# A change to a kernel

A Trainium2 kernel in Tile. Each change is traced through the code before it is run; then its result is given, and at the end why.

## The inputs

From the reference program:

~~~python
D_MODEL = 1024
BATCH = 1
SEQ = 512
DEPTH = 2
HEAD_DIM = 64
A_HEADS = 4
DILATED_PATTERNS = ((128, 1), (512, 4), (2048, 16))
WIN_BLOCK = 64
B_HEADS = 8
MLA_Q_LORA = 384
MLA_KV_LORA = 256
MLA_NOPE = 64
MLA_ROPE = 32
MLA_V = 64
ROPE_THETA = 10000.0
C_HEADS = 4
DIFF_QK = 32
DIFF_V = 64
D_FF = 2816
QUERY_BLOCK = 128
EPS = 1e-6
NEG_INF = -1e30
A_COLS = 3 * A_HEADS * HEAD_DIM
B_COLS = MLA_Q_LORA + MLA_KV_LORA + MLA_ROPE
C_COLS = 2 * (C_HEADS * 2 * DIFF_QK) + C_HEADS * DIFF_V
N_IN = A_COLS + B_COLS + C_COLS
D_MIX = A_HEADS * HEAD_DIM + B_HEADS * MLA_V + C_HEADS * DIFF_V
kernel_name = "hybrid_dilated_mla_diff_macaron_encoder"
_drawn_inputs = setup_inputs
def setup_inputs(seed: int = 0) -> dict:
    key = jax.random.key(seed)
    ks = iter(jax.random.split(key, 32))
    f32 = jnp.float32
    def dense(shape, fan_in):
        return jax.random.normal(next(ks), shape, f32) * (fan_in ** -0.5)
    def gain(shape):
        return 1.0 + 0.02 * jax.random.normal(next(ks), shape, f32)
    return {
        "x": jax.random.normal(next(ks), (BATCH, SEQ, D_MODEL), f32),
        "positions": jnp.broadcast_to(jnp.arange(SEQ, dtype=jnp.int32), (BATCH, SEQ)),
        "ffn1_norm": gain((DEPTH, D_MODEL)),
        "ffn1_w_gate": dense((DEPTH, D_MODEL, D_FF), D_MODEL),
        "ffn1_w_up": dense((DEPTH, D_MODEL, D_FF), D_MODEL),
        "ffn1_w_down": dense((DEPTH, D_FF, D_MODEL), D_FF),
        "mix_norm": gain((DEPTH, D_MODEL)),
        "w_in": dense((DEPTH, D_MODEL, N_IN), D_MODEL),
        "mla_q_norm": gain((DEPTH, MLA_Q_LORA)),
        "mla_w_uq": dense((DEPTH, MLA_Q_LORA, B_HEADS * (MLA_NOPE + MLA_ROPE)), MLA_Q_LORA),
        "mla_kv_norm": gain((DEPTH, MLA_KV_LORA)),
        "mla_w_ukv": dense((DEPTH, MLA_KV_LORA, B_HEADS * (MLA_NOPE + MLA_V)), MLA_KV_LORA),
        "diff_lambda_q1": 0.1 * jax.random.normal(next(ks), (DEPTH, DIFF_QK), f32),
        "diff_lambda_k1": 0.1 * jax.random.normal(next(ks), (DEPTH, DIFF_QK), f32),
        "diff_lambda_q2": 0.1 * jax.random.normal(next(ks), (DEPTH, DIFF_QK), f32),
        "diff_lambda_k2": 0.1 * jax.random.normal(next(ks), (DEPTH, DIFF_QK), f32),
        "diff_head_norm": gain((DEPTH, DIFF_V)),
        "w_out": dense((DEPTH, D_MIX, D_MODEL), D_MIX),
        "ffn2_norm": gain((DEPTH, D_MODEL)),
        "ffn2_w_gate": dense((DEPTH, D_MODEL, D_FF), D_MODEL),
        "ffn2_w_up": dense((DEPTH, D_MODEL, D_FF), D_MODEL),
        "ffn2_w_down": dense((DEPTH, D_FF, D_MODEL), D_FF),
        "final_norm": gain((D_MODEL,)),
    }
def setup_inputs(seed=0):
    import zlib
    import numpy as np
    out = dict(_drawn_inputs(seed))
    spreads = {}
    factors = {'ffn1_norm': 4.17,
     'mix_norm': 2.944,
     'mla_q_norm': 8.0,
     'mla_kv_norm': 8.0,
     'diff_lambda_k2': 4.032,
     'diff_head_norm': 5.375,
     'ffn2_norm': 5.408,
     'final_norm': 2.741}
    for name, (base, spread) in spreads.items():
        noise = np.random.default_rng([zlib.crc32(name.encode()), seed]).standard_normal(out[name].shape)
        drawn = base * np.exp(spread * noise) if base else spread * noise
        out[name] = __import__('jax').numpy.asarray(drawn.astype(out[name].dtype))
    for name, factor in factors.items():
        out[name] = (out[name] * factor).astype(out[name].dtype)
    return out
~~~

## The kernel

This version passes the check below. Parts that the changes do not touch are left out, as marked.

~~~python
import heapq
import math
from contextlib import ExitStack
from functools import partial
import numpy as np
import concourse.bass as bass
import concourse.tile as tile
from concourse import mybir
F32 = mybir.dt.float32
F32R = mybir.dt.float32r
I32 = mybir.dt.int32
AF = mybir.ActivationFunctionType
ALU = mybir.AluOpType
AX = mybir.AxisListType
P = 128
D = 1024
S = 512
DEPTH = 2
DFF = 2816
# ... lines 20 to 26 stand in the diff
CUT = 288
A_SLOPE = [2.0 ** -(2 * i + 1) for i in range(4)]
C_SLOPE = [2.0 ** -(2 * i + 2) for i in range(4)]
BIG = 3.0e38
G_F1, G_MIX, G_F2, G_FIN, G_Q, G_KV, G_DH = 0, 16, 32, 48, 56, 62, 66
NG = 68
C_ID, C_BONES, C_ONES, C_INV, C_SGN, C_CSC, C_ASC = 0, 128, 256, 384, 385, 386, 388
NCONST = 390
class Base:
    def __init__(self, pool, shape, dtype, name, n):
        self.pool, self.shape, self.dtype, self.name, self.n = pool, list(shape), dtype, name, n
        self.log = []
        self.users = 0
        self.tile = self.place = None
class View:
    def __init__(self, base, box, shape, cuts, plain=True):
        self.base, self.box, self.shape, self.cuts, self.plain = base, box, shape, cuts, plain
    def __getitem__(self, idx):
        if not isinstance(idx, tuple):
            idx = (idx,)
        box, shape = list(self.box), []
        dim = 0
        for d, n in enumerate(self.shape):
            i = idx[d] if d < len(idx) else slice(None)
            if isinstance(i, int):
                lo, hi = i, i + 1
            else:
                lo, hi, _ = i.indices(n)
                shape.append(len(range(*i.indices(n))))
            if self.plain:
                a = self.dims[d] if hasattr(self, "dims") else d
                box[a] = (box[a][0] + lo, box[a][0] + hi)
        v = View(self.base, box, shape, self.cuts + [lambda t: t[idx]], self.plain)
        if self.plain:
            dims = self.dims if hasattr(self, "dims") else list(range(len(self.shape)))
            v.dims = [a for d, a in enumerate(dims) if not (d < len(idx) and isinstance(idx[d], int))]
            if any(isinstance(i, slice) and i.step not in (None, 1) for i in idx):
                v.plain = False
        return v
    def _same(self, cut, shape=None, plain=None):
        v = View(self.base, self.box, self.shape if shape is None else shape, self.cuts + [cut],
                 self.plain if plain is None else plain)
# ... lines 69 to 71 left out
    def bitcast(self, dt):
        return self._same(lambda t: t.bitcast(dt))
    def rearrange(self, pattern, shape, **kw):
        return self._same(lambda t: t.rearrange(pattern, **kw), shape, False)
    def broadcast_to(self, shape):
        return self._same(lambda t: t.broadcast_to(shape), shape, False)
    def real(self):
        t = self.base.tile
        for c in self.cuts:
            t = c(t)
        return t
    def free(self):
        n = 1
# ... lines 85 to 90 stand in the diff
def overlap(a, b):
    return all(x[0] < y[1] and y[0] < x[1] for x, y in zip(a, b))
class Engine:
    def __init__(self, rec, name, nc_eng):
        self.rec, self.name, self.nc_eng = rec, name, nc_eng
    def __getattr__(self, what):
        fn = getattr(self.nc_eng, what)
        def record(*args, after=(), **kw):
            return self.rec.add(self.name, what, fn, args, kw, after)
        return record
SETS = {AF.Silu: 1, AF.Exp: 2, AF.Ln: 2, AF.Sin: 3}
HOP = {("PE", "ACT"): 140, ("PE", "DVE"): 140, ("ACT", "DVE"): 70, ("DVE", "ACT"): 70, ("ACT", "PE"): 205, ("DVE", "PE"): 200,
       ("POOL", "PE"): 90, ("ACT", "POOL"): 155, ("DVE", "POOL"): 145, ("POOL", "ACT"): 15, ("POOL", "DVE"): 15}
class Recorder:
    def __init__(self, nc, pools, sizes, window):
        self.nc = nc
        self.pools, self.sizes, self.window = pools, sizes, window
        self.ops = []
        self.n = 0
        self.hold = {}
        self.tensor = Engine(self, "PE", nc.tensor)
        self.vector = Engine(self, "DVE", nc.vector)
        self.scalar = Engine(self, "ACT", nc.scalar)
        self.gpsimd = Engine(self, "POOL", nc.gpsimd)
        self.sync = Engine(self, "DMA", nc.sync)
    def tile(self, pool, shape, dtype, name):
        self.n += 1
        b = Base(pool, shape, dtype, f"{name}_{self.n}", self.n)
        return View(b, [(0, s) for s in shape], list(shape), [])
    def cost(self, eng, what, args, kw, out):
        n = out.free() if isinstance(out, View) else 1
        psum = any(isinstance(a, View) and a.base.pool == "psum" for a in args[1:])
# ... lines 123 to 126 left out
        if eng == "DVE":
            if what in ("tensor_copy", "tensor_scalar") and not psum:
# ... lines 129 to 131 left out
            return 65 + 1.05 * n + (64 if any(isinstance(a, View) and a.free() == 1 for a in args[1:]) else 0), 60
        if eng == "ACT":
            if what == "preload_act_table_set":
                return 1283, 0
            t = (55 if psum else 95) + 0.835 * n
# ... lines 137 to 145 stand in the diff
        o.prio, o.hold = o.idx, self.hold
        views = [a for a in list(args) + list(kw.values()) if isinstance(a, View)]
        out = args[0] if args and isinstance(args[0], View) else None
        o.writes = [v for v in (out, kw.get("accum_out")) if v is not None]
        if eng == "DMA" and out is None:
            out = next(iter(views))
        o.reads = [v for v in views if not any(v is w for w in o.writes)] + list(after)
        o.dur, o.lat = self.cost(eng, what, args, kw, out)
        o.func = 2 if what == "preload_act_table_set" else SETS.get(args[2], 0) if what == "activation" else 0
        deps = set()
        for v in o.reads:
            for i, box, w in v.base.log:
                if w and overlap(box, v.box):
                    deps.add(i)
        for v in o.writes:
            for i, box, w in v.base.log:
                if overlap(box, v.box):
                    deps.add(i)
# ... lines 164 to 166 left out
        for v in o.reads:
            v.base.log.append((o.idx, v.box, False))
        for v in o.writes:
            inside = lambda box: all(y[0] <= x[0] and x[1] <= y[1] for x, y in zip(box, v.box))
            v.base.log = [e for e in v.base.log if not inside(e[1])] if v.plain else v.base.log
            v.base.log.append((o.idx, v.box, True))
        o.deps = deps
        self.ops.append(o)
        return o
    def spans(self):
        first, last = {}, {}
# ... lines 178 to 181 left out
        load = {p: np.zeros(len(self.ops) + 1, np.int32) for p in self.sizes}
# ... lines 183 to 187 left out
    def schedule(self):
# ... lines 189 to 192 left out
        for o in ops:
            waits[o.idx] = len(o.deps)
            for i in o.deps:
                outs[i].append(o.idx)
        load, first, last = self.spans()
# ... lines 198 to 200 left out
        left = {}
# ... lines 202 to 205 left out
        done = [False] * len(ops)
        oldest = 0
        table = 0
        order = []
        for o in ops:
            if not waits[o.idx]:
# ... lines 212 to 214 left out
        while nleft:
            while releases and releases[0][0] <= t:
                _, k, pool, n = heapq.heappop(releases)
# ... lines 218 to 299 left out
        return order
    def issue(self):
        for o in self.schedule():
            for b in o.bases.values():
                if b.tile is None:
                    kw = {} if b.place is None else {"tag": f"{b.pool}{b.place}"}
                    b.tile = self.pools[b.pool].tile(b.shape, b.dtype, name=b.name, **kw)
            real = lambda a: a.real() if isinstance(a, View) else a
            o.fn(*[real(a) for a in o.args], **{k: real(a) for k, a in o.kw.items()})
def slowly(steps, n):
    for _ in steps:
        for _ in range(n):
            yield
def finish(steps):
    while True:
# ... lines 315 to 318 left out
class Kern:
    def __init__(self, ctx, tc, io, out):
        self.nc = tc
        self.io = io
        self.out = out
        self.n = 0
        self.nd, self.ba = [], [[] for _ in range(4)]
        self.running = []
    def name(self, s):
        self.n += 1
        return f"{s}_{self.n}"
    def slot(self, s, dt=F32, parts=P):
# ... lines 331 to 341 stand in the diff
        return self.nc.tile("psum", [P, S], F32, s)
    def col(self, s, n=1):
        return self.nc.tile("small", [P, n], F32, s)
    def start(self, steps):
        self.running.append(steps)
    def tick(self):
        for g in list(self.running):
            if next(g, 1):
                self.running.remove(g)
    def ticking(self, steps):
        for _ in steps:
            self.tick()
    def settle(self):
        while self.running:
# ... lines 356 to 367 stand in the diff
    def load_piece(self, n):
# ... lines 369 to 380 stand in the diff
            nc.gpsimd.dma_start(t[:, 1], b[0], accum_op=ALU.add)
        elif kind == "b":
            nc.sync.dma_start(t[:, 1], b[3])
        else:
            nc.sync.dma_start(t[:, 0], b[2])
            nc.gpsimd.dma_start(t[:, 0], b[3], accum_op=ALU.add)
            nc.sync.dma_start(t[:, 1], b[1])
        return t
    def split_piece(self, n):
        nc = self.nc
# ... lines 391 to 419 stand in the diff
        mm = partial(self.nc.tensor.matmul, **kw)
        mm(ps, a[0], b[0], start=first, stop=False)
        mm(ps, a[0], b[1], start=False, stop=False)
        mm(ps, a[1], b[0], start=False, stop=last)
    class Norm:
        pass
    def norm_chunk(self, nm, src, gain, last):
        nc = self.nc
        lo = None
        if gain is not None and nm.fold:
            self.start(self.norm_fold(nm, src, gain, nm.n))
            nm.n += 1
        elif gain is not None:
            lo = self.norm_split(nm, src, gain)
        sq = self.slot("sq")
        nc.scalar.activation(sq, src, AF.Square)
# ... lines 436 to 438 left out
        if nm.acc is None:
            nm.acc = sq
        else:
            nc.gpsimd.tensor_tensor(nm.acc, nm.acc, sq, ALU.add)
# ... lines 443 to 447 left out
    def norm_split(self, nm, src, gain):
        nc = self.nc
        hi, lo = self.pair("xg")
        nc.scalar.activation(hi, src, AF.Copy, scale=gain)
        nm.xg.append((hi, lo))
        return lambda: nc.vector.scalar_tensor_tensor(lo, src, gain, hi.bitcast(F32), ALU.mult, ALU.subtract)
    def norm_fold(self, nm, src, gain, m):
        nc = self.nc
        left, right = slice(0, HS), slice(HS, S)
        g = self.slot("xg")
        nm.xg[m] = g
        nc.scalar.activation(g, src, AF.Copy, scale=gain)
# ... lines 460 to 481 left out
        t, fac, g1 = nm.t[m], nm.fac[m], nm.xg[m]
# ... lines 483 to 493 left out
        nc.scalar.copy(h, t34)
        if not nm.plain:
            nc.vector.tensor_tensor(vl, g, vh.bitcast(F32), ALU.subtract)
        yield
        nc.vector.tensor_tensor(l2, t[:, right], h2.bitcast(F32), ALU.subtract)
        nc.vector.tensor_tensor(l, t34, h.bitcast(F32), ALU.subtract)
        fac["21"], fac["22"] = (vh[:, left], vl[:, left]), (vh[:, right], vl[:, right])
        fac["T3"], fac["T4"] = (h[:, left], l[:, left]), (h[:, right], l[:, right])
    def new_norm(self, dim=D, table=False, fold=False):
        nm = Kern.Norm()
        nm.fold, nm.fac, nm.t, nm.plain, nm.n = fold, {}, {}, None, 0
        nm.xg, nm.acc, nm.r, nm.rc, nm.dim, nm.table = {} if fold else [], None, None, None, dim, table
        return nm
    def rstd_steps(self, acc, ones, dim, parts=P):
        nc = self.nc
        hi, lo = self.pair("ss")
        nc.scalar.copy(hi, acc)
        yield
        nc.vector.scalar_tensor_tensor(lo, acc, EPS * dim / parts, hi.bitcast(F32), ALU.add, ALU.subtract)
        yield
        ps = self.ps("ssq")
        nc.tensor.matmul(ps, ones, hi, start=True, stop=False)
        nc.tensor.matmul(ps, ones, lo, start=False, stop=True)
        yield
        y = self.slot("y")
        nc.scalar.activation(y, ps, AF.Ln, scale=1.0 / dim)
        nc.scalar.activation(y, y, AF.Exp, scale=-0.5)
        yield
        t = self.slot("nt")
        nc.vector.scalar_tensor_tensor(t, y, -0.5, y, ALU.mult, ALU.mult)
        nc.vector.scalar_tensor_tensor(t, ps, 1.0 / dim, t, ALU.mult, ALU.mult)
        r = self.slot("r")
# ... lines 526 to 532 stand in the diff
            yield
            (eng or nc.vector).tensor_tensor(lo, src, hi.bitcast(F32), ALU.subtract)
        else:
            nc.scalar.activation(hi, src, AF.Copy, scale=scale)
            yield
            nc.vector.scalar_tensor_tensor(lo, src, scale, hi.bitcast(F32), ALU.mult, ALU.subtract)
        return hi, lo
    def rcol_steps(self, nm):
        nc = self.nc
        while nm.r is None:
# ... lines 543 to 545 left out
        ps = self.ps("rc")
# ... lines 547 to 551 left out
        nm.rc = c
    def setup(self, blocks):
        nc, io = self.nc, self.io
        warm = self.slot("warm")
        nc.vector.memset(warm, 0.0)
        ps = self.ps("warm")
        for n in (S, S, P):
            nc.tensor.matmul(ps[:, 0:n], warm[:, 0:P], warm[:, 0:n], start=True, stop=True)
        self.gains = nc.tile("keep", [P, NG], F32, "gains")
# ... lines 561 to 573 stand in the diff
            nc.sync.dma_start(x[k], io["xT"][:, k, :])
            if k == 0:
                nc.sync.dma_start(self.gains, io["gains"])
            g = self.gains_cols(G_F1, k)
            xh, xl = self.pair("xg")
            nc.scalar.activation(xh, x[k], AF.Copy, scale=g)
# ... lines 580 to 588 stand in the diff
        self.cst = cst
        rep = nc.tile("keep", [P, 256], F32R, "rep")
        nc.vector.tensor_copy(rep, cst[:, C_BONES:C_BONES + 256])
        self.bones = rep[:, 0:P]
        self.ones = rep[:, P:2 * P]
        for k in range(KD):
            self.start(self.norm_chunk(nm, x[k], None, k == KD - 1))
        def fold():
# ... lines 597 to 599 left out
        self.start(fold())
        return nm
    def setup_angles(self):
        nc, io = self.nc, self.io
        cst = self.cst
        self.posr = nc.tile("keep", [P, S], I32, "posr")
        nc.sync.dma_start(self.posr, io["pos"].partition_broadcast(P))
        self.posc = nc.tile("keep", [P, QC], I32, "posc")
        nc.sync.dma_start(self.posc, io["posc"])
        ang = self.slot("ang")
        nc.vector.tensor_copy(ang, self.posr)
        nc.vector.tensor_scalar(ang, ang, cst[:, C_INV:C_INV + 1], None, ALU.mult)
        kk = self.slot("kk")
        magic = 1.5 * 2.0 ** 23
        nc.vector.tensor_scalar(kk, ang, 1.0 / (2 * math.pi), magic, ALU.mult, ALU.add)
        nc.vector.tensor_scalar(kk, kk, magic, None, ALU.subtract)
        c1 = 6.28125
        c2 = float(np.float32(np.floor((2 * math.pi - c1) * 2.0 ** 21) / 2.0 ** 21))
        c3 = 2 * math.pi - c1 - c2
        for c in (c1, c2, c3):
            nc.vector.scalar_tensor_tensor(ang, kk, -c, ang, ALU.mult, ALU.add)
        lim = 3.1415925
        nc.vector.tensor_scalar(ang, ang, lim, -lim, ALU.min, ALU.max)
        self.sinT = nc.tile("keep", [P, S], F32, "sinT")
        self.cosT = nc.tile("keep", [P, S], F32, "cosT")
# ... lines 625 to 628 left out
        nc.vector.tensor_scalar(self.cosT, kk, -2.0, 1.0, ALU.mult, ALU.add)
    def setup_bias(self, q):
        nc = self.nc
        d, f, nd = self.slot("di", I32), self.slot("df"), self.slot("nd")
        nc.gpsimd.tensor_tensor(d, self.posr, self.posc[:, q:q + 1].broadcast_to([P, S]), ALU.subtract)
# ... lines 634 to 637 left out
        t = nc.tile("dram", [P, S], F32, f"nd{q}")
        nc.sync.dma_start(t, nd)
        self.nd.append(t)
        for h in range(4):
            b = self.slot("bi")
            nc.sync.dma_start(b, self.io["lncm"][h, :, q, :])
            yield
            nc.gpsimd.tensor_tensor(b, b, nd, ALU.add)
            t = nc.tile("dram", [P, S], F32, f"ba{h}_{q}")
            nc.sync.dma_start(t, b)
            self.ba[h].append(t)
    def setup_all(self):
        self.setup_angles()
        for q in range(QC):
            yield
# ... lines 653 to 701 stand in the diff
        self.product(pss[0], w[0], nm.plain, range(KD - 1), 0, KD - 1)
        w.append(self.weight())
# ... lines 704 to 729 stand in the diff
        nc.vector.tensor_tensor(lo, t, hi.bitcast(F32), ALU.subtract)
    def down_steps(self, nm, m, ps, x, after):
        nc = self.nc
        t = self.slot("dt")
        nc.vector.scalar_tensor_tensor(t, ps, 0.5, nm.r, ALU.mult, ALU.mult)
        nc.vector.tensor_tensor(x, x, t, ALU.add)
        if after is None:
            nc.sync.dma_start(self.xd[m], x)
            return
        self.x[m] = x
        yield
# ... lines 741 to 754 stand in the diff
            x = {}
            def load_x(m):
                if m < KD:
                    x[m] = self.slot("x")
                    nc.sync.dma_start(x[m], xs[m])
            load_x(0)
            load_x(1)
            for m in range(KD):
                load_x(m + 2)
                if final and half == 1 and m == KD - 1:
                    self.x[m] = x[m]
# ... lines 766 to 774 stand in the diff
        c = slice(qc * P, (qc + 1) * P)
        for i, (q, k) in enumerate(terms):
            self.nc.tensor.matmul(ps, q[:, c], k, start=i == 0, stop=i == len(terms) - 1)
        return ps
    def stack(self, s, parts):
        t = self.slot(s, F32R)
        n = 0
        for src in parts:
            m = src.shape[0]
            self.nc.sync.dma_start(t[n:n + m].bitcast(F32), src.bitcast(F32))
            n += m
        return t[0:n]
    def biased_max(self, ps, bias, scale):
        p, nm = self.slot("p"), self.col("nm")
        self.nc.vector.tensor_tensor_reduce(p, ps, bias, -scale, BIG, ALU.add, ALU.min, accum_out=nm)
        return p, p, nm, -1.0
    def plain_max(self, ps):
        nm = self.col("nm")
        self.nc.vector.tensor_reduce(nm, ps, AX.X, ALU.max, negate=True)
        return None, ps, nm, 1.0
    def exp(self, e):
        p, src, nm, scale = e
        if p is None:
            p = self.slot("p")
        s = self.col("s")
        self.nc.scalar.activation(p, src, AF.Exp, bias=nm, scale=scale, accum_out=s)
        return p, s
    def new_pt(self):
        return (self.bigt("pth", [P, QC, S], F32R), self.bigt("ptl", [P, QC, S], F32R))
    def turn(self, u, pt):
        nc = self.nc
        ps = self.ps("tr")
# ... lines 807 to 811 left out
    def turned_hi(self, u):
        hi, lo, src = u["t"]
        self.nc.scalar.copy(hi, src)
    def turned_lo(self, u):
        hi, lo, src = u["t"]
# ... lines 817 to 819 left out
        ps = self.ps("av")
# ... lines 821 to 829 left out
    def put_v(self, v, kc, ps, rc):
        nc = self.nc
        src = ps.rearrange("p (a e c) -> p a e c", [P, 2, 2, 64], e=2, c=64)
        dst = v[:, :, kc, :].rearrange("p a (f c) -> p a f c", [P, 2, 4, 64], f=4)
        hi = dst[:, :, 0:4:3, :]
        lo = dst[:, :, 1:3, :]
        nc.scalar.activation(hi, src, AF.Copy, scale=rc)
# ... lines 837 to 840 left out
    def mix_blocks(self, l):
        io = self.io
# ... lines 843 to 851 left out
    def project(self, nm, act, cols=P):
        w = self.weight()
        ps = self.ps("pj")
# ... lines 855 to 875 left out
        hi, lo = self.pair(s)
# ... lines 877 to 900 left out
    def mix(self, l, nm, after):
        nc, io = self.nc, self.io
# ... lines 903 to 905 left out
        def stack_c(t, side):
            def act(x):
                hl = yield from self.split_steps(x, "cs", self.cst[:, C_CSC + t:C_CSC + t + 1] if side == "q" else None)
# ... lines 909 to 915 left out
        def stack_a(t, side):
            def act(x):
                hl = yield from self.split_steps(x, "as", self.cst[:, C_ASC + t:C_ASC + t + 1] if side == "q" else None)
# ... lines 919 to 964 left out
        def fill():
# ... lines 966 to 1019 left out
        def head_a(h):
            def load(u):
# ... lines 1022 to 1027 left out
        def head_c(h):
            pr, odd = divmod(h, 2)
            def load(u):
# ... lines 1031 to 1062 left out
        def prep_pair(pr):
# ... lines 1064 to 1070 left out
            qe = self.slot("qe")
# ... lines 1072 to 1078 left out
            ke = self.slot("ke")
            nc.vector.tensor_tensor(ke, ps, nkv.r, ALU.mult)
            sq, sk = self.split_steps(qe, "qe", eng=nc.gpsimd), self.split_steps(ke, "ke", eng=nc.gpsimd)
# ... lines 1082 to 1084 left out
            qe, ke = finish(sq), finish(sk)
# ... lines 1086 to 1102 left out
        def post(u):
            kind, pr = u["pair"]
# ... lines 1105 to 1121 left out
            into = None
            if kind == "b":
                if pr % 2 == 0:
                    bt["mx"] = self.bigt("mx", [P, 2, 2, S], F32R)
                into = bt["mx"][:, pr % 2, 0], bt["mx"][:, pr % 2, 1]
            mixed[k] = yield from self.split_steps(o, "mx", eng=None if kind == "c" else nc.gpsimd, into=into)
        pairs = [("c", 0), ("c", 1), ("a", 0), ("a", 1)] + [("b", i) for i in range(4)]
        units = []
        for kind, pr in pairs:
# ... lines 1131 to 1137 left out
        at = lambda j: units[j] if 0 <= j < n else None
# ... lines 1139 to 1175 left out
        order = T["order"]
# ... lines 1177 to 1191 left out
            ps = self.ps("po")
# ... lines 1193 to 1199 left out
    def run(self):
        nc, g = self.nc, self.gains_cols
        blocks = []
        self.slow = set()
# ... lines 1204 to 1208 left out
        nm = self.setup(blocks)
# ... lines 1210 to 1218 left out
        for l in range(DEPTH):
# ... lines 1220 to 1225 left out
            if l + 1 < DEPTH:
# ... lines 1227 to 1230 left out
    def finale(self, nm):
        nc = self.nc
        last = KD - 1
        gain = [self.gains_cols(G_FIN, k) for k in range(KD)]
        sums = []
        halves = [slice(0, CUT), slice(CUT, S)]
        def after(m):
            sq = self.slot("sq")
# ... lines 1239 to 1241 left out
            if m:
                (nc.gpsimd if m < last - 2 else nc.vector).tensor_tensor(sums[0], sums[0], sq, ALU.add)
            else:
                sums.append(sq)
            if m == last - 2:
                nc.scalar.preload_act_table_set("natural_log_exp_and_others", after=[sq])
            if m == last - 1:
                yield
                hi, lo = self.pair("ss")
                nc.scalar.copy(hi, sums[0])
                nc.vector.scalar_tensor_tensor(lo, sums[0], EPS * D / P, hi.bitcast(F32), ALU.add, ALU.subtract)
                yield
                sums[:] = [self.ps("ssq") for _ in halves]
                for ps, hv in zip(sums, halves):
# ... lines 1256 to 1270 stand in the diff
                nc.vector.scalar_tensor_tensor(t[:, hv], ps[:, hv], 0.5, nm.r[:, hv], ALU.mult, ALU.mult)
                nc.vector.tensor_tensor(x[:, hv], x[:, hv], t[:, hv], ALU.add)
                nc.scalar.activation(sq[:, hv], x[:, hv], AF.Square)
                nc.tensor.matmul(ssq[:, hv], self.cst[:, C_ONES:C_ONES + P], sq[:, hv], start=False, stop=True)
                nc.scalar.activation(y[:, hv], ssq[:, hv], AF.Ln, scale=1.0 / D)
                nc.scalar.activation(y[:, hv], y[:, hv], AF.Exp, scale=-0.5)
                nc.vector.scalar_tensor_tensor(nt[:, hv], y[:, hv], -0.5, y[:, hv], ALU.mult, ALU.mult)
                nc.vector.scalar_tensor_tensor(nt[:, hv], ssq[:, hv], 1.0 / D, nt[:, hv], ALU.mult, ALU.mult)
                nc.vector.scalar_tensor_tensor(r[:, hv], nt[:, hv], 1.5, y[:, hv], ALU.add, ALU.mult)
            outs = [self.bigt("out", [P, 4, S]) for _ in range(2)]
            for hv in halves:
                for k in range(KD):
                    o, x = outs[k // 4][:, k % 4, hv], self.x[k][:, hv]
                    if k < last:
                        (nc.gpsimd if k in (0, 2) else nc.vector).tensor_tensor(o, x, r[:, hv], ALU.mult)
                    else:
                        nc.vector.scalar_tensor_tensor(o, x, gain[k], r[:, hv], ALU.mult, ALU.mult)
                    if k % 2:
                        nc.sync.dma_start(self.out[:, k - 1:k + 1, hv], outs[k // 4][:, k % 4 - 1:k % 4 + 1, hv])
# ... lines 1290 to 1297 stand in the diff
        pool = lambda name, bufs, **kw: ctx.enter_context(tc.tile_pool(name=name, bufs=bufs, **kw))
        pools = {"keep": pool("keep", 1)}
        for name in SIZES:
            pools[name] = pool(name, 1, **({"space": bass.MemoryType.PSUM} if name == "psum" else {}))
        pools["dram"] = pool("dram", 1, space=bass.MemoryType.DRAM)
        rec = Recorder(tc.nc, pools, SIZES, WINDOW)
        Kern(None, rec, io, out).run()
        rec.issue()
def host_layout(inp):
    f = {k: np.asarray(v) for k, v in inp.items()}
    ca = np.ascontiguousarray
    a = {}
    a["xT"] = ca(f["x"][0].T.reshape(KD, P, S).transpose(1, 0, 2))
    pos = f["positions"].astype(np.int32, copy=False)
    a["pos"] = ca(pos.reshape(1, S))
    a["posc"] = ca(pos.reshape(QC, P).T)
    def gu(w):
# ... lines 1315 to 1321 stand in the diff
    a["wf"] = ca(np.stack([w[..., c:c + P] for c in feats], axis=1))
    a["wva"] = ca(np.concatenate([w[..., 512:768], w[..., 1408:1440]], axis=-1))
    a["wvc"] = ca(w[..., 1952:2208])
    uq = f["mla_w_uq"].reshape(DEPTH, 3, P, 8, 96)
    nope = uq[..., :64].reshape(DEPTH, 3, P, 4, P)
    rope = uq[..., 64:].reshape(DEPTH, 3, P, 2, P)
    a["wuq"] = ca(np.concatenate([nope, rope], axis=3).transpose(0, 2, 3, 1, 4))
    ukv = f["mla_w_ukv"].reshape(DEPTH, 2, P, 8, 128)
    a["wkvn"] = ca(ukv[..., :64].reshape(DEPTH, 2, P, 4, P).transpose(0, 2, 3, 1, 4))
    a["wkvv"] = ca(ukv[..., 64:].reshape(DEPTH, 2, P, 512).transpose(0, 2, 1, 3))
    a["wo"] = ca(f["w_out"].reshape(DEPTH, KD, P, KD, P).transpose(0, 3, 2, 1, 4))
    def cols(v):
        return v.reshape(-1, P).T
    dh = f["diff_head_norm"]
    a["gains"] = ca(np.concatenate([
        cols(f["ffn1_norm"]), cols(f["mix_norm"]), cols(f["ffn2_norm"]), cols(f["final_norm"]),
        cols(f["mla_q_norm"]), cols(f["mla_kv_norm"]), np.concatenate([dh, dh], axis=1).T], axis=1))
    a["lams"] = ca(np.concatenate([f["diff_lambda_q1"], f["diff_lambda_k1"],
                                   f["diff_lambda_q2"], f["diff_lambda_k2"]], axis=1))
    c = np.zeros((P, NCONST), np.float32)
    p = np.arange(P)
    c[:, C_ID:C_ID + P] = np.eye(P)
    c[:, C_BONES:C_BONES + P] = (p[:, None] // 64) == (p[None, :] // 64)
    c[:, C_ONES:C_ONES + P] = 1.0
    inv = np.float32(10000.0) ** (-np.arange(16, dtype=np.float32) / np.float32(16))
    c[:, C_INV] = inv[p % 16]
    c[:, C_SGN] = np.where(p % 32 < 16, -1.0, 1.0)
# ... lines 1349 to 1352 left out
    d = np.abs(np.arange(S)[:, None] - np.arange(S)[None, :])
# ... lines 1354 to 1358 left out
def kernel(**inputs):
# ... lines 1360 to 1362 left out
    arrays, io = {}, {}
    for name, a in host_layout(inputs).items():
        arrays[f"in_{name}_dram"] = a
        io[name] = nc.dram_tensor(f"in_{name}_dram", a.shape, mybir.dt.from_np(a.dtype), kind="ExternalInput").ap()
# ... lines 1367 to 1372 left out
~~~

## The check

Each version is built for the chip and then run in the instruction-level simulator with its race detector on. The run must end, and the outputs must be finite and agree with the reference within bounds. A version can fail by a data race, a semaphore race, a deadlock, NaN or inf, wrong values, a read of memory that it has not written, or a refusal by the build. The simulator fills memory that was never written with NaN and refuses most reads of bytes that still belong to an earlier tile. Tile gives a tile its slot at its first write; tiles of one tag take their slots in the order in which the code first writes them, while other ready work may be reordered; a deadlock over slots is found when the kernel is built.

## Change 1, to the kernel above

~~~diff
--- before.py
+++ after.py
@@ -20,7 +20,7 @@
 KD = D // P
 QC = S // P
 NJ = DFF // P
-HJ = NJ // 2
+NH = (12, 10)
 HD = KD // 2
 HS = S // 2
 EPS = 1e-6
@@ -85,6 +85,11 @@
         for s in self.shape[1:]:
             n *= s
         return n
+class Rows:
+    def __init__(self, n, tiles):
+        self.n, self.tiles = n, tiles
+    def __getitem__(self, idx):
+        return self.tiles[idx[1] // self.n][(idx[0], idx[1] % self.n) + tuple(idx[2:])]
 class Op:
     __slots__ = ("idx", "eng", "fn", "args", "kw", "dur", "lat", "reads", "writes", "deps", "waits", "outs",
                  "start", "end", "func", "prio", "bases", "hold", "who")
@@ -137,9 +142,9 @@
             return t + (180 if "accum_out" in kw else 93 if isinstance(kw.get("scale"), View) else 0), 60
         if eng == "POOL":
             if what == "dma_start":
-                return 1000, 3000
+                return 900, 4200
             return (120 + 1.08 * n if what == "tensor_scalar" else 145 + 2.11 * n), 60
-        return max(650, out.shape[0] * 4 * n / 360), 2000
+        return max(650, out.shape[0] * 4 * n / 360), 2600
     def add(self, eng, what, fn, args, kw, after):
         o = Op()
         o.idx, o.eng, o.fn, o.args, o.kw = len(self.ops), eng, fn, args, kw
@@ -331,11 +336,13 @@
         return self.nc.tile("slots", [parts, S], dt, s)
     def pair(self, s):
         return self.slot(s + "h", F32R), self.slot(s + "l", F32R)
-    def duo(self, s, shape=(P, 2, S), dt=F32R):
-        return self.nc.tile("duo", list(shape), dt, s)
-    def dpair(self, s):
-        t = self.duo(s)
-        return t[:, 0], t[:, 1]
+    def rows(self, s, shape, dt=F32R):
+        n = 1
+        for d in shape[2:]:
+            n *= d
+        n = min(S // n, shape[1])
+        return Rows(n, [self.nc.tile("slots", [P, min(n, shape[1] - i)] + list(shape[2:]), dt, s)
+                        for i in range(0, shape[1], n)])
     def bigt(self, s, shape, dt=F32):
         return self.nc.tile("big", shape, dt, s)
     def ps(self, s):
@@ -356,12 +363,16 @@
             self.tick()
     def stream(self, blocks):
         self.pieces = []
+        self.loads = []
         for n, b in enumerate(blocks):
+            at = len(self.pieces)
             if isinstance(b, tuple):
-                b = [b[1][:, i // 2, HD * (i % 2):HD * (i % 2) + HD] for i in range(4)]
-                self.pieces += [(kind, b) for kind in "abcd"]
+                bs = [[w[:, i // 2, HD * (i % 2):HD * (i % 2) + HD] for i in range(4)] for w in b]
+                self.pieces += [(kind, b) for kind in "abcd" for b in bs]
+                self.loads += [at + i for i in (0, 1, 4, 5, 2, 3, 6, 7)]
             else:
                 self.pieces.append(("slow" if n in self.slow else "", b))
+                self.loads.append(at)
         self.raw = {}
         self.halves = {}
         self.nload = self.nsplit = self.nget = 0
@@ -369,12 +380,13 @@
         nc = self.nc
         kind, b = self.pieces[n]
         if kind in ("", "slow"):
-            t = self.duo("wr", b.shape, F32)
-            nc.sync.dma_start(t, b)
+            t = self.rows("wr", b.shape, F32)
+            for i, a in enumerate(t.tiles):
+                nc.sync.dma_start(a, b[:, t.n * i:t.n * i + a.shape[1]])
             return t
         if kind == "d":
             return None
-        t = self.duo("wr", (P, 2, HD, P), F32)
+        t = self.rows("wr", (P, 2, HD, P), F32)
         if kind == "a":
             nc.sync.dma_start(t[:, 0], b[0])
             nc.sync.dma_start(t[:, 1], b[2])
@@ -391,29 +403,36 @@
         kind = self.pieces[n][0]
         t = self.raw[n]
         if kind == "b":
-            nc.vector.tensor_tensor(t[:, 0], self.raw[n + 1][:, 0], self.raw[n - 1][:, 0], ALU.add)
+            nc.vector.tensor_tensor(t[:, 0], self.raw[n + 2][:, 0], self.raw[n - 2][:, 0], ALU.add)
         elif kind == "d":
-            t = self.duo("wr", (P, 1, HD, P), F32)
-            nc.vector.tensor_tensor(t[:, 0], self.raw[n - 2][:, 0], self.raw[n - 1][:, 1], ALU.add)
-        hi, lo = self.duo("wh", t.shape), self.duo("wl", t.shape)
-        nc.scalar.copy(hi, t)
-        (nc.gpsimd if kind == "slow" else nc.vector).tensor_tensor(lo, t, hi.bitcast(F32), ALU.subtract)
+            t = self.rows("wr", (P, 1, HD, P), F32)
+            nc.vector.tensor_tensor(t[:, 0], self.raw[n - 4][:, 0], self.raw[n - 2][:, 1], ALU.add)
+        hi, lo = (Rows(t.n, [self.nc.tile("slots", a.shape, F32R, s) for a in t.tiles]) for s in ("wh", "wl"))
+        for a, h, l in zip(t.tiles, hi.tiles, lo.tiles):
+            nc.scalar.copy(h, a)
+            (nc.gpsimd if kind == "slow" else nc.vector).tensor_tensor(l, a, h.bitcast(F32), ALU.subtract)
         self.halves[n] = (hi, lo)
     def advance(self, ahead=1):
-        while self.nload < len(self.pieces) and self.nload < self.nget + T["load"]:
-            self.raw[self.nload] = self.load_piece(self.nload)
+        while self.nload < len(self.pieces):
+            n = self.loads[self.nload]
+            if self.nload >= self.nget + T["load" if self.pieces[n][0] in tuple("abcd") else "plainload"]:
+                break
+            if n not in self.raw:
+                self.raw[n] = self.load_piece(n)
             self.nload += 1
-        fold = self.pieces[min(self.nget, len(self.pieces) - 1)][0] in "abcd" and self.pieces[self.nget][0]
-        while self.nsplit < self.nload and self.nsplit < self.nget + 1 + (T["split"] if fold else ahead):
-            if self.pieces[self.nsplit][0] == "b" and self.nload < self.nsplit + 2:
-                break
-            if self.nsplit not in self.halves:
-                self.split_piece(self.nsplit)
+        fold = self.pieces[self.nget][0] in tuple("abcd")
+        while self.nsplit < len(self.pieces) and self.nsplit < self.nget + 1 + (T["split"] if fold else ahead):
+            n = self.nsplit
+            if n not in self.halves:
+                kind = self.pieces[n][0]
+                if any(m not in self.raw for m in ((n, n + 2) if kind == "b" else (n,))):
+                    break
+                self.split_piece(n)
             self.nsplit += 1
     def weight(self, ahead=1):
         self.advance(ahead)
         w = self.halves.pop(self.nget)
-        self.raw.pop(self.nget - 3, None)
+        self.raw.pop(self.nget - 6, None)
         self.nget += 1
         return w
     def mm3(self, ps, a, b, first, last, **kw):
@@ -526,7 +545,7 @@
         nc.vector.scalar_tensor_tensor(r, t, 1.5, y, ALU.add, ALU.mult)
         return r
     def split_steps(self, src, s, scale=None, eng=None, into=None):
-        hi, lo = into or (self.pair(s) if s in ("qe", "ke") else self.dpair(s))
+        hi, lo = into or (self.pair(s))
         nc = self.nc
         if scale is None:
             nc.scalar.copy(hi, src)
@@ -561,13 +580,13 @@
         nm = self.new_norm(table=True, fold=True)
         self.stream(blocks)
         src = self.pieces[0][1]
-        t = self.duo("wr", src.shape, F32)
-        hi, lo = self.duo("wh", t.shape), self.duo("wl", t.shape)
-        def part(c):
-            nc.sync.dma_start(t[:, c], src[:, c])
-            nc.scalar.copy(hi[:, c], t[:, c])
-            nc.vector.tensor_tensor(lo[:, c], t[:, c], hi[:, c].bitcast(F32), ALU.subtract)
-        part(slice(0, 2))
+        t, hi, lo = self.rows("wr", src.shape, F32), self.rows("wh", src.shape), self.rows("wl", src.shape)
+        def part(i, c):
+            a, h, l = (v.tiles[i][:, c] for v in (t, hi, lo))
+            nc.sync.dma_start(a, src[:, HD * i + c.start:HD * i + c.stop])
+            nc.scalar.copy(h, a)
+            nc.vector.tensor_tensor(l, a, h.bitcast(F32), ALU.subtract)
+        part(0, slice(0, 2))
         x = [self.slot("x") for _ in range(KD)]
         nm.plain = []
         for k in range(KD):
@@ -580,9 +599,9 @@
             nc.vector.scalar_tensor_tensor(xl, x[k], g, xh.bitcast(F32), ALU.mult, ALU.subtract)
             nm.plain.append((xh, xl))
             if k == 0:
-                part(slice(2, KD))
+                part(0, slice(2, HD))
+                part(1, slice(0, HD))
         self.raw[0], self.halves[0] = t, (hi, lo)
-        self.nload = self.nsplit = 1
         cst = nc.tile("keep", [P, NCONST], F32, "cst")
         nc.sync.dma_start(cst, io["consts"])
         self.ident = cst[:, C_ID:C_ID + P]
@@ -653,49 +672,73 @@
             yield from self.setup_bias(q)
     def ffn_blocks(self, l, f):
         out = []
-        for h in range(2):
-            for j in range(HJ):
-                w = self.io["wgu"][l, f, h * HJ + j]
-                out += [w[:, 0], w[:, 1]] if (l, f, h) == (0, 0, 0) and j < T["plain"] else [("gu", w)]
+        for h, n in enumerate(NH):
+            at = sum(NH[:h])
+            for j in range(at, at + n, 2):
+                w = [self.io["wgu"][l, f, j + i] for i in range(2)]
+                out += [v[:, i] for v in w for i in range(2)] if (l, f, j) == (0, 0, 0) else [tuple(w)]
             for m in range(KD):
-                out.append(self.io["wdn"][l, f, h, m, :, 0:6])
-                out.append(self.io["wdn"][l, f, h, m, :, 6:11])
+                out += [self.io["wdn"][l, f, m, :, k:min(k + 4, at + n)] for k in range(at, at + n, 4)]
         return out
     def product(self, ps, w, rhs, ks, first, last, i0=0):
         for k in ks:
             self.mm3(ps, (w[0][:, k - i0, :], w[1][:, k - i0, :]), rhs[k], k == first, k == last)
             if k % 2:
                 self.tick()
-    def folded(self, ps, w, i, nm, fac, first):
-        for k in range(HD):
-            while fac not in nm.fac.get(k, ()):
-                self.tick()
-            self.mm3(ps[:, 0:HS], (w[0][:, i, k, :], w[1][:, i, k, :]), nm.fac[k][fac],
-                     first and k == 0, k == HD - 1, skip_group_check=not first)
-        self.tick()
+    def folded(self, ps, ws, i, nm, fac, new):
+        for n, w in enumerate(ws):
+            for k in range(HD):
+                while fac not in nm.fac.get(k, ()):
+                    self.tick()
+                self.mm3(ps[:, HS * n:HS * n + HS], (w[0][:, i, k, :], w[1][:, i, k, :]), nm.fac[k][fac],
+                         new and n == k == 0, k == HD - 1, skip_group_check=not (new and n == 0))
+            self.tick()
     def gate_up(self, nm, hi, lo):
         nc = self.nc
-        left, right = slice(0, HS), slice(HS, S)
         r1, r7, r2 = (self.ps("gu") for _ in range(3))
-        s1, s2, u, t = (self.slot(n) for n in ("s1", "s2", "u", "t1"))
-        w = self.weight()
+        s1, s7, s2, ul, ur, tl = (self.slot(n) for n in ("s1", "s7", "s2", "u", "u", "t1"))
+        two = lambda: [self.weight(), self.weight()]
+        w = two()
         self.folded(r1, w, 0, nm, "11", True)
-        nc.scalar.copy(s1[:, left], r1[:, left])
+        nc.scalar.copy(s1, r1)
         self.folded(r7, w, 1, nm, "T3", True)
-        nc.scalar.copy(s1[:, right], r7[:, left])
-        w = self.weight()
+        nc.scalar.copy(s7, r7)
+        w = two()
         self.folded(r1, w, 0, nm, "T2", False)
-        nc.scalar.copy(s2[:, left], r1[:, left])
+        nc.scalar.copy(s2, r1)
         self.folded(r7, w, 1, nm, "T4", False)
-        nc.vector.tensor_tensor(u[:, left], r7[:, left], s2[:, left], ALU.add)
-        w = self.weight()
+        nc.vector.tensor_tensor(ul, r7, s2, ALU.add)
+        w = two()
         self.folded(r1, w, 0, nm, "T1", False)
-        nc.vector.tensor_tensor(u[:, right], r1[:, left], s1[:, right], ALU.add)
+        nc.vector.tensor_tensor(ur, r1, s7, ALU.add)
         self.folded(r2, w, 1, nm, "21", True)
-        nc.vector.tensor_tensor(t[:, left], r2[:, left], s1[:, left], ALU.add)
-        w = self.weight()
+        nc.vector.tensor_tensor(tl, r2, s1, ALU.add)
+        w = two()
         self.folded(r1, w, 0, nm, "22", False)
-        self.start(self.gate_steps(nm, r1, t, u, hi, lo))
+        self.start(self.gate_steps(nm, (tl, r1), (ul, ur), hi, lo))
+    def gate_steps(self, nm, t, u, hi, lo):
+        nc = self.nc
+        by_tile = lambda a: a.rearrange("p (j s) -> p j s", [P, 2, HS], j=2)
+        while nm.r is None:
+            yield
+        tl, r1 = t
+        tr = self.slot("t1")
+        r = by_tile(nm.r)
+        for h, (a, b) in reversed(list(enumerate(((tl, tl), (tr, r1))))):
+            nc.vector.tensor_tensor(by_tile(a), by_tile(b), r[:, h:h + 1].broadcast_to([P, 2, HS]), ALU.mult)
+        yield
+        nc.scalar.activation(tl, tl, AF.Silu)
+        nc.scalar.activation(tr, tr, AF.Silu)
+        yield
+        for h, a in enumerate((tl, tr)):
+            nc.vector.scalar_tensor_tensor(a, u[h], -1.0, a, ALU.mult, ALU.mult)
+        yield
+        half = [slice(0, HS), slice(HS, S)]
+        for h, a in enumerate((tl, tr)):
+            nc.scalar.copy(hi[:, :, half[h]], by_tile(a))
+        yield
+        for h, a in enumerate((tl, tr)):
+            nc.vector.tensor_tensor(lo[:, :, half[h]], by_tile(a), hi[:, :, half[h]].bitcast(F32), ALU.subtract)
     def gate_up_plain(self, nm, hi, lo):
         w = [self.weight()]
         pss = [self.ps("gu"), self.ps("gu")]
@@ -704,26 +747,17 @@
         self.product(pss[1], w[1], nm.plain, range(KD - 1), 0, KD - 1)
         for g in range(2):
             self.product(pss[g], w[g], nm.plain, [KD - 1], 0, KD - 1)
-        self.start(self.gate_steps(nm, pss[0], None, pss[1], hi, lo))
-    def gate_steps(self, nm, r1, t, u, hi, lo):
-        nc = self.nc
-        left, right = slice(0, HS), slice(HS, S)
+        self.start(self.gate_steps_plain(nm, pss, hi, lo))
+    def gate_steps_plain(self, nm, pss, hi, lo):
+        nc = self.nc
         while nm.r is None:
             yield
-        plain = t is None
-        if plain:
-            t = self.slot("t1")
-            nc.vector.tensor_tensor(t, r1, nm.r, ALU.mult)
-        else:
-            nc.vector.tensor_tensor(t[:, right], r1[:, left], nm.r[:, right], ALU.mult)
-            nc.vector.tensor_tensor(t[:, left], t[:, left], nm.r[:, left], ALU.mult)
+        t = self.slot("t1")
+        nc.vector.tensor_tensor(t, pss[0], nm.r, ALU.mult)
         yield
         nc.scalar.activation(t, t, AF.Silu)
         yield
-        if plain:
-            nc.vector.tensor_tensor(t, u, t, ALU.mult)
-        else:
-            nc.vector.scalar_tensor_tensor(t, u, -1.0, t, ALU.mult, ALU.mult)
+        nc.vector.tensor_tensor(t, pss[1], t, ALU.mult)
         yield
         nc.scalar.copy(hi, t)
         yield
@@ -741,14 +775,18 @@
         yield from after(m)
     def ffn(self, nm, xs, after, task=None, final=None):
         nc = self.nc
-        for half in range(2):
+        for half, nh in enumerate(NH):
             hh = [self.bigt("hh", [P, 4, S], F32R) for _ in range(3)]
             hl = [self.bigt("hl", [P, 4, S], F32R) for _ in range(3)]
-            h = [(hh[k // 4][:, k % 4, :], hl[k // 4][:, k % 4, :]) for k in range(HJ)]
-            for j in range(HJ):
+            h = [(hh[k // 4][:, k % 4, :], hl[k // 4][:, k % 4, :]) for k in range(nh)]
+            for j in range(0, nh, 2):
                 if j == 4 and task and half == 0:
                     self.start(slowly(task, 6))
-                (self.gate_up_plain if nm.plain and half == 0 and j < T["plain"] else self.gate_up)(nm, *h[j])
+                if nm.plain and half == j == 0:
+                    self.gate_up_plain(nm, *h[0])
+                    self.gate_up_plain(nm, *h[1])
+                else:
+                    self.gate_up(nm, hh[j // 4][:, j % 4:j % 4 + 2, :], hl[j // 4][:, j % 4:j % 4 + 2, :])
             if half == 1:
                 nm.xg = nm.fac = nm.t = nm.plain = None
                 xs = [self.xd[m] for m in range(KD)]
@@ -766,9 +804,9 @@
                     final(h)
                     return
                 ps = self.ps("dn")
-                for c in range(2):
+                for c in range(0, nh, 4):
                     w = self.weight()
-                    self.product(ps, w, h, range(6 * c, 6 + 5 * c), 0, HJ - 1, 6 * c)
+                    self.product(ps, w, h, range(c, min(c + 4, nh)), 0, nh - 1, c)
                 self.start(self.down_steps(nm, m, ps, x[m], after if half == 1 else None))
     def scores(self, terms, qc):
         ps = self.ps("sc")
@@ -1256,15 +1294,15 @@
                     nc.tensor.matmul(ps[:, hv], self.ones, hi[:, hv], start=True, stop=False)
                     nc.tensor.matmul(ps[:, hv], self.ones, lo[:, hv], start=False, stop=False)
         def final(h):
-            ws = [self.weight() for _ in range(2)]
+            ws = [self.weight() for _ in range(0, len(h), 4)]
             x = self.x[last]
             t, sq, y, nt, r = (self.slot(s) for s in ("dt", "sq", "y", "nt", "r"))
             for i, hv in enumerate(halves):
                 ps = self.ps("dn")
-                for k in range(HJ):
-                    w = ws[k // 6]
-                    self.mm3(ps[:, hv], (w[0][:, k % 6, :], w[1][:, k % 6, :]), [a[:, hv] for a in h[k]],
-                             k == 0, k == HJ - 1)
+                for k in range(len(h)):
+                    w = ws[k // 4]
+                    self.mm3(ps[:, hv], (w[0][:, k % 4, :], w[1][:, k % 4, :]), [a[:, hv] for a in h[k]],
+                             k == 0, k == len(h) - 1)
                     self.tick()
                 self.settle()
                 ssq = sums[i]
@@ -1290,8 +1328,8 @@
         self.ffn(nm, self.xd, after, final=final)
     def gains_cols(self, base, k):
         return self.gains[:, base + k:base + k + 1]
-T = {'plain': 2, 'load': 6, 'split': 2, 'offs': (1, 3, 5, 6), 'fill': (3, 3, 3, 2, 2, 2, 1), 'v': 18, 'pairs': (22, 32, 40), 'tl': 1, 'po': 2, 'grp': 2, 'yst': 2, 'pool': (4, 5, 11, 17, 19, 21, 23, 25), 'cstt': 3, 'psc': 0, 'order': (0, 6, 1, 3, 7, 4, 2, 5)}
-SIZES = {'slots': 49, 'duo': 13, 'big': 6, 'psum': 8, 'small': 24}
+T = {'load': 10, 'split': 4, 'plainload': 6, 'offs': (1, 3, 5, 6), 'fill': (3, 3, 3, 2, 2, 2, 1), 'v': 18, 'pairs': (22, 32, 40), 'tl': 1, 'po': 2, 'grp': 2, 'yst': 2, 'pool': (4, 5, 11, 17, 19, 21, 23, 25), 'cstt': 3, 'psc': 0, 'order': (0, 6, 1, 3, 7, 4, 2, 5)}
+SIZES = {'slots': 75, 'big': 6, 'psum': 8, 'small': 24}
 WINDOW = {'PE': 600, 'ACT': 250, 'DVE': 400, 'POOL': 1200, 'DMA': 250}
 def emit(tc, io, out):
     with ExitStack() as ctx, tc.manual_schedule():
@@ -1315,7 +1353,7 @@
         return w.reshape(DEPTH, KD, P, NJ, P).transpose(0, 3, 2, 1, 4)
     a["wgu"] = ca(np.stack([np.stack([gu(f[n + "_w_gate"]), gu(f[n + "_w_up"])], axis=3)
                             for n in ("ffn1", "ffn2")], axis=1))
-    a["wdn"] = ca(np.stack([f[n + "_w_down"].reshape(DEPTH, 2, HJ, P, KD, P).transpose(0, 1, 4, 3, 2, 5)
+    a["wdn"] = ca(np.stack([f[n + "_w_down"].reshape(DEPTH, NJ, P, KD, P).transpose(0, 3, 2, 1, 4)
                             for n in ("ffn1", "ffn2")], axis=1))
     w = f["w_in"].reshape(DEPTH, KD, P, -1).transpose(0, 2, 1, 3)
     feats = [0, 128, 256, 384] + [768 + P * i for i in range(5)] + [1440 + P * i for i in range(4)]
~~~

### Trace

1. The diff, hunk by hunk.
- `HJ` becomes `NH = (12, 10)`; the sum is 22 = 2816/128.
- New class `Rows`: row r maps to tile r//n, local row r%n.
- DMA cost constants change, which alters the recorder's issue order and slot placement.
- `duo`/`dpair` are replaced by `rows`, drawn from pool "slots".
- `stream`, `load_piece`, `split_piece`, `advance`, `weight`: two weight blocks interleave as a0 a1 b0 b1 c0 c1 d0 d1, with a separate load order.
- `split_steps` always uses `pair`.
- `setup`: piece 0 is loaded in three parts; `nload = nsplit = 1` is removed.
- `ffn_blocks`, `folded`, `gate_up`, `gate_steps`: two j share each PSUM bank, columns 0:256 and 256:512.
- `ffn`, `final`: down weights come in groups of 4.
- `T`, `SIZES`, host layout of `wdn`.

2. `rows` shapes. Gate block (128, 8, 128): n = min(512//128, 8) = 4, two tiles [128,4,128]. Folded raw (128,2,4,128): product 512, n = 1, two tiles [128,1,4,128]; `t[:, 1]` gives tile 1, row 0. Kind d: one tile. Down block of 2 rows: n = 2, one tile. Every tile is at most 2048 bytes per partition. Space: 13 duos of 4096 bytes equal 26 slots of 2048, and 49+26 = 75, so the total is unchanged. A mix block with a row wider than 512 would give n = 0; `mix_blocks` is left out. On the host, `wva` rows are 288 wide (n = 1, up to 8 tiles) and `wvc` rows 256 wide (n = 2). In `split_piece`, `Rows(t.n, ...)` copies the shapes, so hi and lo index like the raw.

3. Piece offsets. With at = 0: a0=0, a1=1, b0=2, b1=3, c0=4, c1=5, d0=6, d1=7. The comprehension evaluates `bs` with the old `b`, and its inner `b` is local. For b at n=2, `raw[n + 2]` is c0 and `raw[n - 2]` is a0; n=3 gives c1 and a1. For d at n=6, `raw[n - 4]` is b0 and `raw[n - 2]` is c0; n=7 gives b1 and c1. These are the old relations, doubled. `t[:, 0]` of b is written by the add before `nc.scalar.copy(h, a)` reads it, and d's split follows b's because `nsplit` only ascends.

4. Is a raw popped too early? `weight` at nget = g pops raw[g−6], after `self.halves.pop(g)`, so everything up to g is split. Later splits n ≥ g+1 reach back to n−4 ≥ g−3, above the popped key. Could a popped raw be loaded twice through `if n not in self.raw`? Each load position is visited once, and raw[0] is skipped at position 0 during the first `advance`, before any pop. Neither happens.

5. Is `halves[nget]` always present? Load positions: b0, b1 at at+4, at+5; c0, c1 at at+2, at+3. At nget = at+2, positions below at+12 may load, so b0 and c0 exist. The loop may stop at a plain piece beyond nget+6, which lies past every position needed. For d, `raw[n] = None` is stored, so the key exists. First FFN: pieces 0–3 are plain; at nget=0 positions 1–3 load (<6), then 4–9 (<10). Piece 0 is in `halves` and `nsplit` steps over it; it cannot be re-split after its pop, since `nsplit` is already 2.

6. `setup`. `part(0, 0:2)`, `part(0, 2:4)` and `part(1, 0:4)` read `src` rows 0:2, 2:4 and 4:8, covering all 8 rows. `product` reads `w[0][:, k - i0, :]`, which for k=7 is tile 1, row 3.

7. PSUM flags in `folded`. `new and n == k == 0` sets `start` only on the first matmul into the bank. The Trainium skill, "PSUM — Partial Sum Buffer", states that `first_mm` clears the written-bits of the whole bank on the quadrants written, that a matmul without it overwrites where the bit is clear, and that later groups on disjoint columns may rely on this. The output spans 128 partitions. For r1: n=0, k=0 clears the bank and writes 0:256; n=1, k=0 has `start=False`, finds 256:512 clear and overwrites; later k add. The calls with `new=False` (T2, T1, 22) add on both halves. The Trainium skill, "TensorE: Matmul & The Clock Gate", states that matmuls start and end in program order, so n=1 follows the clearing matmul. The flag `skip_group_check` is False only for the group that really starts. Stale data does not enter.

8. Algebra against the old lines. Old u-left = r7 + s2 maps to `ul`; u-right = r1 + copy of r7 maps to `ur = r1 + s7`; t-left = r2 + s1 maps to `tl`; t-right = r1·r maps to `tr`. Each slot now holds one sequence half, for j in columns 0:256 and j+1 in 256:512. `r[:, h:h + 1]` picks sequence half h of `nm.r`: h=0 for `tl`, h=1 for `tr`, broadcast over the two j. `hi[:, :, half[h]]` has shape [128,2,256], with j along dim 1, matching `by_tile(a)`. `tr` is first written from r1 before the Silu reads it. `s1` is copied from full r1, both halves written by then.

9. Operands and ordering. Each new VectorE instruction has at most one PSUM input (r7, r1, r2, r1), all starting at partition 0. The broadcast is a zero step on a free dim. `by_tile` views keep the full box, so the recorder's dependencies are conservative: `nc.scalar.copy(s1, r1)` is logged as a read, and the T2 matmuls overlap it and depend on it. ScalarE's copy of r1 and a later VectorE read of r1 are separated by matmul writes that depend on the first. The two `hi` halves are disjoint boxes of one SBUF tile.

10. Down projection. Half 0: k = 0,4,8, three blocks; `range(c, min(c + 4, nh))` with i0 = c gives local rows 0–3, last = 11. Half 1: at = 12, blocks 12:16, 16:20, 20:22, and c = 8 runs k = 8, 9 with last = 9. `hh` holds 3×4 = 12 rows. Host `wdn` axes become (l, m, p, j, c), indexed `[l, f, m, :, k:...]` correctly. `final`: len(h) = 10, three weights, k=9 is ws[2] row 1. Piece counts: 6 pairs plus 24 blocks, then 5 pairs plus 24 blocks, matching `ffn`; the first pair is gate, up, gate, up for two `gate_up_plain` calls. A late `gate_steps` for j=8,9 in half 1 needs five ticks; lines between are partly left out, and the first product ticks only 4 times before k=8. The same need existed with the last j before, and lines 741–766 show a gap-free region only in part, so the deciding `settle` is not printed here.

11. Step 10's count, resolved: `gate_steps` segments are multiply, Silu, multiply, hi, lo, so five ticks once `nm.r` exists. Between `start` and the matmul at k=8, no `settle` appears in the printed `ffn` lines; ticks come at k = 1, 3, 5, 7, which is four. Tick 4 writes hi only. At k=8, `mm3` reads `b[1]`, the lo of h[8], before tick 5 at k=9 records its write. The old loop had ticks at 1,3,5,7,9 before k=10, exactly five. Half 0 survives only in part: last pair j=10,11, ticks 1,3,5,7,9 precede k=10, five. Half 1 falls one short. `weight` does not tick.

12. Weighing. Half 0 closes exactly; in half 1, m=0, the matmuls at k=8 and k=9 read `hl[2]` rows 0 and 1, recorded before any write to that tile, so the recorder orders the write after the read. This holds on every schedule. `hl[2]` is a fresh tile whose first access is that read, so the forecast is a read of unwritten or stale bytes; a build refusal of a tile read before writing, or a slot shortage at 75, ranks below.

Verdict before the run: it reads memory that it has not written, or goes out of bounds (chance of passing: 6 in 100).

### Result

The version read memory that it had not written, or went out of bounds.

~~~text
RuntimeError: Attempt to read data for sbuf tensor hl_533_4044 (id: 800) accessed memory that's potentially conflicting with
  - hh_46_1741 (line 311, 
~~~

## Trying a fix

Trace step 11 found it: `hl_533` fits half 1's third `hl` tile, read before its write; `hh_46` fits an earlier tile on those bytes. The message is cut. `gate_steps` must record `lo` by its fourth tick; dropping its last `yield` does so without draining other tasks.

~~~diff
--- before.py
+++ after.py
@@ -737,5 +737,4 @@
         for h, a in enumerate((tl, tr)):
             nc.scalar.copy(hi[:, :, half[h]], by_tile(a))
-        yield
         for h, a in enumerate((tl, tr)):
             nc.vector.tensor_tensor(lo[:, :, half[h]], by_tile(a), hi[:, :, half[h]].bitcast(F32), ALU.subtract)
~~~

The fourth tick, after k = 7, now records both `hi` and `lo`, so k = 8 and 9 depend on them; half 0 gains one spare tick. Tile counts stay. The changed recording order can shift slot placement. A hidden risk is the order of the two column groups sharing one `start`: their boxes are disjoint, and the recorder's relevant lines are partly left out. A pass is still likelier. Chance of passing: 77 in 100.

The patched version passed the check.

The run confirms that, with `lo` recorded by the fourth tick, the check passes; the patched version was not run on a chip. The patch cures the fault: both writes are recorded before k = 8. "must record `lo` by its fourth tick" is too strong: one more tick before that product would also do. It gives up the recording gap between `hi` and `lo`, and half 1 has no spare tick.

## Why change 1 failed

The deciding rule comes from the code: `Recorder.add` makes a read depend only on writes already logged, and makes a later write wait for that read. Recording order therefore fixes which comes first, on every schedule. The passing kernel had the same tick rule, but its last row was k = 10, and five ticks preceded it. A chip would be harmed too (not run): the code orders the read before the write, so stale values enter the sum for m = 0.

The trace in hindsight. Step 11 decided it, and the recount agrees. Step 10 is false in "lines between are partly left out" and "the deciding `settle` is not printed here": `ffn` is printed without a gap, in the listing and the diff together, and has no `settle` before the down loop. Step 11's "Half 0 survives only in part" is false: ticks after k = 1, 3, 5, 7, 9 give all five before k = 10. Step 1's "always uses `pair`" leaves out `into`, which `post` passes for kind "b". Step 2's mix-block shapes rested on the left-out `mix_blocks`. Step 7's "so n=1 follows the clearing matmul" does not follow from the engine's order alone: the engine keeps the order in which matmuls are issued, but `schedule` chooses that order, and the printed lines of `Recorder.add` draw no dependency between the two disjoint column boxes. Whether lines 164 to 166 or `schedule` keep that order is left out. The result settles step 12's doubts: the build accepted the early read and found no slot shortage. The patched version passed, so no second fault showed in the check.

To carry over. Where writes are recorded by a generator that advances one step per tick, and a change alters group sizes or loop lengths, count the ticks between the last `start` and the first read of its output against the generator's steps, for each group size separately.
